# A change to a kernel

A Trainium2 kernel in raw Bass. Each change is traced through the code before it is run; then its result is given, and at the end why.

## The inputs

From the reference program:

~~~python
D_MODEL = 1024
BATCH = 1
SEQ = 256
DEPTH = 2
CONV_WIDTH = 512
CONV_GROUPS = 8
CONV_K = 3
MLA_HEADS = 8
MLA_Q_LORA = 256
MLA_KV_LORA = 128
MLA_NOPE = 64
MLA_ROPE = 32
MLA_V = 64
MLA_QK = MLA_NOPE + MLA_ROPE
ROPE_THETA = 10000.0
DIL_PATTERNS = ((128, 1), (512, 4), (2048, 16))
DIL_GROUPS = len(DIL_PATTERNS)
DIL_HEADS = 8
DIL_HEAD_DIM = 64
DIL_WIDTH = DIL_HEADS * DIL_HEAD_DIM
N_BRANCH = 3
Q_BLOCK = 128
EPS = 1e-6
SPLIT_SIZES = ((CONV_WIDTH,) * 4
               + (MLA_Q_LORA, MLA_KV_LORA, MLA_ROPE, MLA_HEADS * MLA_V)
               + (DIL_GROUPS * DIL_WIDTH,) * 3 + (DIL_WIDTH,)
               + (N_BRANCH * D_MODEL,))
SPLIT_POINTS = tuple(int(v) for v in np.cumsum(SPLIT_SIZES)[:-1])
N_IN = int(sum(SPLIT_SIZES))
DEPTH_2 = 1
CTX_LEN = 256
GRID_W = 64
HEAD_DIM = 64
GQA_HEADS = 8
GQA_KV_HEADS = 2
GQA_GROUP = GQA_HEADS // GQA_KV_HEADS
DIFF_HEADS = 4
DIFF_V_DIM = 2 * HEAD_DIM
MIX_WIDTH = GQA_HEADS * HEAD_DIM + DIFF_HEADS * DIFF_V_DIM
def setup_inputs(seed=0):
    out = dict(first_inputs(seed))
    for name, value in second_inputs(seed + 1).items():
        if name != "x":
            out[name + "_2"] = value
    return out
def setup_inputs(seed=0):
    import zlib
    import numpy as np
    out = dict(_drawn_inputs(seed))
    spreads = {}
    factors = {'conv_b': 3.55,
     'q_a_norm_g': 8.0,
     'kv_a_norm_g': 8.0,
     'mla_q_norm_g': 7.841,
     'mla_k_norm_g': 7.309,
     'dil_q_norm_g': 8.0,
     'dil_k_norm_g': 6.934,
     'g_attn_2': 4.295,
     'gqa_q_norm_2': 8.0,
     'gqa_k_norm_2': 8.0,
     'diff_subln_2': 22.935,
     'b_router_2': 42.808,
     'b_in_2': 52.11,
     'b_out_2': 64.0,
     'g_ffn_2': 7.562}
    for name, (base, spread) in spreads.items():
        noise = np.random.default_rng([zlib.crc32(name.encode()), seed]).standard_normal(out[name].shape)
        drawn = base * np.exp(spread * noise) if base else spread * noise
        out[name] = jnp.asarray(drawn.astype(out[name].dtype))
    for name, factor in factors.items():
        out[name] = (out[name] * factor).astype(out[name].dtype)
    return out
~~~

## The kernel

This version passes the check below. Parts that the changes do not touch are left out, as marked.

~~~python
from contextlib import ExitStack
import concourse.bass as bass
from concourse import mybir
F32 = mybir.dt.float32
F32R = mybir.dt.float32r
I32 = mybir.dt.int32
ALU = mybir.AluOpType
ACT = mybir.ActivationFunctionType
AX = mybir.AxisListType
P = 128
T = 256
TT = T // P
# ... lines 13 to 16 left out
W = 512
HALF = 64
MQK, MROPE, MHEADS = 96, 32, 8
GROUPS, DHEADS = 3, 8
NEXP = 32
# ... lines 22 to 25 left out
LRING = 2
PARTS = 3
# ... lines 28 to 30 left out
COL_AB, COL_AC, COL_AX, COL_AZ, COL_LORA = 0, 512, 1024, 1536, 2048
COL_BZ, COL_DQ, COL_DK, COL_DV, COL_CZ, COL_GATE = 2464, 2976, 4512, 6048, 7584, 8096
# ... lines 33 to 39 left out
UNITS = [("ada", None, (0,))]
HEAD = len(UNITS)
LATENT = [("mq", None, (h, t)) for h in range(2) for t in range(TT)]
LATENT += [("mkv", None, (h, t)) for h in range(2) for t in range(TT)]
LONG = [("lora", ())] + [(kind, (g,)) for kind in ("dq", "dk", "dv") for g in range(GROUPS)]
LONG += [("z", (0,)), ("z", (1,))]
for n_, (kind, who) in enumerate(LONG):
    UNITS += [(kind, n_, (*who, t)) for t in range(TT)]
    if n_ >= 2 and LATENT:
        UNITS.append(LATENT.pop(0))
    if n_ in ADA_AFTER:
        UNITS.append(("ada", None, (ADA_AFTER[n_],)))
PREP = len(UNITS)
# ... lines 53 to 61 stand in the diff
UNITS += [("out", 25 + n, (n, p)) for n in range(2) for p in range(2)]
NU = len(UNITS)
NT = 28
SPLIT = [(x[1], u) for u, x in enumerate(UNITS) if x[0] in ("lora", "dq", "dk", "dv", "z", "ac", "ax", "ab",
                                                            "az", "gate", "out") and x[2][-1] == 0
         or x[0] == "merge" and x[2][0] == 0]
NQ = 4 * len(SPLIT)
QUARTER = {u: 4 * i for i, (_, u) in enumerate(SPLIT)}
NQ_PREP, NQ_FILL, NQ_MERGED = QUARTER[PREP], QUARTER[FILL], QUARTER[MERGED]
assert NQ % PARTS == 0
# ... lines 72 to 79 left out
NORMED = [u for u, x in enumerate(UNITS) if x[0] in ("lora", "dq", "mq", "mkv", "dk")]
NN = len(NORMED)
MEANS = [[u] if UNITS[u][0] in ("mq", "mkv") else [u, u + 1] for u in NORMED
         if UNITS[u][0] in ("mq", "mkv") or UNITS[u][2][-1] == 0]
MEAN_OF = {u: i for i, us in enumerate(MEANS) for u in us}
NG = len(MEANS)
ZUNITS = [u for u, x in enumerate(UNITS) if x[0] in ("z", "az")]
TURN = {}
LONG_AT = [u for u in range(PREP) if u in QUARTER]
for n_, at_ in enumerate(LONG_AT):
# ... lines 90 to 94 left out
QN = 6
JOBS = [("mla", h) for h in range(0, MHEADS, 2)]
# ... lines 97 to 100 left out
for job in JOBS:
    n_ = 6 if job[0] == "dil" and job[2] == 1 else 3
    ROUNDS.append([[(w, c) for c in range(a, min(a + 2, n_)) for w in range(2)] for a in range(0, n_, 2)])
NR = sum(map(len, ROUNDS))
FIRST_ROUND = [sum(map(len, ROUNDS[:j])) for j in range(NJ + 1)]
STEPS = [[(0, 1), (2,)] if job[0] == "dil" and job[2] == 1 else [(0, 1, 2)] for job in JOBS]
FIRST_STEP = [sum(map(len, STEPS[:j])) for j in range(NJ + 1)]
QUARTERS = [3, 4] + [3] * (NJ - 1)
assert sum(QUARTERS) == NQ_FILL - NQ_PREP
# ... lines 110 to 116 stand in the diff
BUNITS = [("ka", 0, (t,)) for t in (2, 3, 0, 1)]
BUNITS += [("qa", 1, (t,)) for t in range(TT)]
BFIRST = len(BUNITS)
BCTX = next(u for u, x in enumerate(BUNITS) if x[0] == "ka" and x[2][0] < TT)
# ... lines 121 to 145 left out
for n_ in range(4):
# ... lines 147 to 169 left out
BLOCK_PARAMS = dict(b_ada=48, g_attn=DC, g_ffn=DC, g_final=DC, subln=1, gqa_q=HALF,
                    gqa_k=HALF, lam=4 * HALF, b_router=NEXP, w_router=DC * NEXP, slide=7 * 16 + P, low=DC)
CONSTS = dict(ident=P, cosm=2 * 32, sinm=2 * 32, mask=384, dist=GROUPS * 384, iota=2 * P,
              cosx=2 * 64, sinx=2 * 64, before=P, pick=2 * STACK, expert=3 * NEXP, start=3, job=MAXJOBS)
# ... lines 174 to 176 left out
        out[name] = (at, n)
        at += n
    return out, at
# ... lines 180 to 186 stand in the diff
          w_o, w_ada, w_qkv, w_o2, e_in, eb_in, e_out, eb_out, out, sizes=None, debug=None):
    PER = sizes or CHAINED
    with ExitStack() as ctx:
        def sb(name, shape, dt=F32):
            return ctx.enter_context(nc.sbuf_tensor(name, shape, dt))
        def sem(name):
            return ctx.enter_context(nc.semaphore(name))
# ... lines 194 to 198 left out
            w_lo = early("w_lo", [P, PARTS, 2, W], F32R)
            h_lo = early("h_lo", [P, DC, T], F32R)
        assert 2 * PARTS * 2 * W + DC * T <= (RING - LRING) * TILE
# ... lines 202 to 207 stand in the diff
        silu = sb("silu", [P, DC * 32 + SILU_AT])
        silu_cols = silu[:, SILU_AT:SILU_AT + DC * 32].rearrange("p (c n) -> p c n", n=32)[:, :, 0:2]
        mod = sb("mod", [P, 48, 2])
        par = sb("par", [P, LAYERS * NLP])
        layer_now = [0]
        x = sb("x", [P, DC, T])
# ... lines 214 to 226 left out
        space = sb("space", [P, 20888])
# ... lines 228 to 230 left out
        w_uq_sb = upper[:, 4 * W:4 * W + 2 * 768].rearrange("p (c n) -> p c n", c=2)
        w_ukv_sb = upper[:, 4 * W + 2 * 768:4 * W + 2 * 768 + D]
# ... lines 233 to 238 stand in the diff
        def take(*shape):
            n = 1
# ... lines 241 to 251 left out
        rs = take(16)
        varx, rsx = square[:, 0:T], square[:, T:2 * T]
        stat = take(2, 16)
        pair_probs = take(3 * 768)
        probs = pair_probs[:, 0:2 * 1024].rearrange("p (a n) -> p a n", a=2)
# ... lines 257 to 263 stand in the diff
        dqT = take(12, T)
        dkT = take(12, T)
        dv = take(TT, 3 * W)
        assert top[0] == LATENT_AT
        mqT = take(MHEADS, T)
        mkT = take(MHEADS, T)
        mv = take(TT, W)
        yB = take(4, T)
        yC = take(4, T)
        up = take(4, T + 2)
# ... lines 274 to 279 left out
        mtmp = square
# ... lines 281 to 341 left out
        gate = take(TT, NEXP)
# ... lines 343 to 371 left out
        def l_(name, i=0, n=None):
            a, m = LP[name]
            a += layer_now[0] * NLP
            return par[:, a + i:a + i + (n or m)]
# ... lines 376 to 383 left out
        bank = [ctx.enter_context(nc.psum_tensor(f"bank{i}", [P, W], F32)) for i in range(BANKS)]
        score = ctx.enter_context(nc.psum_tensor("score", [P, 2 * W], F32))
        flip = ctx.enter_context(nc.psum_tensor("flip", [P, W], F32))
# ... lines 387 to 405 left out
        unit_done = sem("unit_done")
# ... lines 407 to 410 left out
        flip_free = sem("flip_free")
        mixed_done = sem("mixed_done")
        rows_ready = sem("rows_ready")
# ... lines 414 to 420 stand in the diff
        qn_ready = sem("qn_ready")
        z_tanh = sem("z_tanh")
        masked = sem("masked")
# ... lines 424 to 429 stand in the diff
        bpar_loaded = sem("bpar_loaded")
        ctanh = sem("ctanh")
# ... lines 432 to 499 left out
        def free_of(u):
            return bank_free[BANK[u]]
        def freed(l, u):
            return l * sum(b == BANK[u] for b in BANK) + sum(b == BANK[u] for b in BANK[:u]) + 2
        def done(l, u):
            return (l + 1) * NU + u + 1
# ... lines 506 to 562 left out
        def block_sync(sp):
# ... lines 564 to 566 left out
            def block_tile(tl):
                src, a, width = {0: (w_qkv, W, 256), 1: (w_qkv, 0, W), 2: (w_qkv, 768, W), 3: (w_qkv, 1280, W), 4: (w_qkv, 1792, W),
# ... lines 569 to 572 left out
                sp.dma_start(ring[:, slot_, :].rearrange("p (c n) -> p c n", c=DC)[:, :, 0:width],
                             columns(src, a, width)).then_inc(landed[slot_], 16)
# ... lines 575 to 577 left out
            sp.wait_ge(unit_done, done(LAYERS - 1, NU - 1))
            block_tile(2)
            block_tile(3)
            sp.wait_ge(unit_done, bdone(BLAST[0]))
            block_tile(4)
            sp.wait_ge(unit_done, bdone(BLAST[2]))
            block_tile(6)
            def expert_tile(we, wo, j):
                if j < 4:
                    src = we.rearrange("(p j r) n -> p j (r n)", p=P, j=4)[:, j, :]
                else:
                    src = wo.rearrange("(b p a) n -> p b (a n)", p=P, b=2)[:, j - 4, :]
                sp.dma_start(ring[:, j, :], src).then_inc(mlanded[j], 16)
            def expert(e, m, first=0):
                we = e_in[bass.ds(e, 1)].rearrange("a k n -> (a k) n")
                wo = e_out[bass.ds(e, 1)].rearrange("a k n -> (a k) n")
                for j in range(first, MRING):
# ... lines 595 to 600 left out
                    sp.sem_inc(asked, 1)
# ... lines 602 to 605 left out
            sp.wait_ge(unit_done, bdone(BLAST[3]))
            block_tile(7)
            block_tile(5)
            sp.wait_ge(unit_done, bdone(BLAST[4]))
# ... lines 610 to 612 left out
            for tl in (11, 12):
                sp.wait_ge(unit_done, bdone(BLAST[{11: 7, 12: 8}[tl]]))
                block_tile(tl)
            sp.wait_ge(unit_done, bdone(BQKV - 1))
# ... lines 617 to 628 left out
            for j, last in ((4, BLAST[5]), (2, NBU - 1)):
                sp.wait_ge(unit_done, bdone(last))
# ... lines 631 to 662 left out
        def block_tensor(pe):
            pe.sem_inc(mused, 4)
            pe.sem_inc(scattered, 1)
# ... lines 666 to 676 left out
            def project(u, parts=(0, 1)):
                kind, _, who = BUNITS[u]
# ... lines 679 to 681 left out
                if kind == "ada":
                    ins = ada_rows(pe, b, w8, parts, who[0], 4)
                    if 1 in parts:
                        ins.then_inc(unit_done, 1)
# ... lines 686 to 692 left out
                for c in range(4 * parts[0], 4 * parts[-1] + 4):
# ... lines 694 to 701 left out
                    if c % 2 == 0:
                        pe.wait_ge((blo_done, values_low)[BSPLIT.index(tl)], c // 2 + 1)
# ... lines 704 to 709 left out
                if 1 in parts:
                    ins.then_inc(unit_done, 1)
# ... lines 712 to 758 left out
            def values(j):
# ... lines 760 to 762 left out
                for r, blocks in enumerate(BROUNDS[j]):
# ... lines 764 to 771 left out
                    for i, (w, c) in enumerate(blocks):
                        if kind == "gqa":
                            kv = hd // 4
# ... lines 775 to 1005 left out
        def block_scalar(act):
# ... lines 1007 to 1015 left out
            def evacuate_block(u):
                kind, _, who = BUNITS[u]
# ... lines 1018 to 1033 left out
            def unturn(u):
                kind, _, who = BUNITS[u]
# ... lines 1036 to 1040 left out
                act.activation(dst, v[:, 0:n, :], ACT.Copy,
                               scale=HALF ** -0.5 if kind in ("qa", "qb") else 1.0).then_inc(flip_free, 1)
# ... lines 1043 to 1097 left out
            for i in range(NBU - BQKV):
                act.wait_ge(x_turned, i + 1)
                for t in range(TT):
                    half = tok_place(t, i // 2)[:, (i % 2) * T:(i % 2 + 1) * T]
# ... lines 1102 to 1107 left out
            for q in range(2):
                for t in range(TT):
                    act.activation(hTM[:, t, :].rearrange("p (k a) -> p a k", k=DC)[:, q * HALF:(q + 1) * HALF, :],
                                   tok_place(t, q).rearrange("p (a k) -> p a k", k=DC), ACT.Copy,
                                   scale=tok_rs[:, t:t + 1]).then_inc(tok_in, 1)
# ... lines 1113 to 1118 left out
            def gathered(n, q):
                act.wait_ge(gathered_half, n)
                src = (flip[:, :], score[:, W:2 * W])[q]
# ... lines 1122 to 1160 left out
        def block_vector(dve, link, steps, base):
# ... lines 1162 to 1199 left out
            def evacuate_block(u):
                kind, _, who = BUNITS[u]
# ... lines 1202 to 1245 left out
                dve.sem_inc(bqn_ready, 1)
# ... lines 1247 to 1251 left out
            def low_stream(s_):
                dve.wait_ge(unit_done, bdone(2 * TT - 1 if s_ else BLAST[2]))
# ... lines 1254 to 1303 left out
            dve.sem_inc(bvar, 1)
# ... lines 1305 to 1309 left out
            for k in range(2):
                pair = mix[:, 4 + 2 * k:6 + 2 * k, :].rearrange("p a t -> p (a t)")
# ... lines 1312 to 1334 left out
            for u in range(BQKV, NBU):
                n, p = BUNITS[u][2]
                dve.wait_ge(unit_done, bdone(u))
# ... lines 1338 to 1384 left out
            for s_ in (glu_free, lin_free, eout_free):
                dve.sem_inc(s_, 1)
# ... lines 1387 to 1406 left out
            dve.tensor_scalar(gate_half, gate, 0.5, None, ALU.mult).then_inc(gate_in, 1)
# ... lines 1408 to 1414 left out
            src, s = cand0, 1
            k = 0
            while s < 96:
# ... lines 1418 to 1420 left out
                src, s, k = dst, 2 * s, k + 1
# ... lines 1422 to 1424 left out
            link(dve.tensor_tensor(jt, to(jshape, cand0), to(jshape, c_("job"), 2), ALU.is_equal))
# ... lines 1426 to 1432 left out
            dve.sem_inc(table_ready, 1)
# ... lines 1434 to 1509 left out
        def _(sp):
            sp.dma_start(turned[:, 0, 0:2 * DC], c_in).then_inc(c_loaded, 16)
            for half in range(2):
                sp.dma_start(x[:, 4 * half:4 * half + 4, :], xT[:, 4 * half:4 * half + 4, :]).then_inc(x_loaded[half], 16)
            sp.dma_start(par[:, :], layer_params.rearrange("p a n -> p (a n)")).then_inc(par_loaded, 16)
            def slot_free(l, n):
# ... lines 1516 to 1518 left out
                layer = l - 1 if n < LRING else l
                split = [u for tl, u in SPLIT if tl == m]
                if split:
                    sp.wait_ge(lo_done, split_count(layer, QUARTER[split[0]] + 3))
                else:
                    sp.wait_ge(unit_done, done(layer, max(u for u, x_ in enumerate(UNITS) if x_[1] == m)))
                sp.sem_inc(asked, 1)
            def tile(l, n, dst, src):
                slot_free(l, n)
                sp.dma_start(dst, src).then_inc(landed[n % LRING], 16)
            def slot(n):
                return ring[:, n % LRING, :].rearrange("p (c n) -> p c n", c=DC)
# ... lines 1531 to 1538 stand in the diff
                    elif l:
                        sp.wait_ge(free_of(MERGED - 1), freed(l - 1, MERGED - 1))
                    sp.sem_inc(asked, 1)
# ... lines 1542 to 1546 left out
                for n, a in enumerate(starts):
# ... lines 1548 to 1566 left out
                sp.sem_inc(landed[(NT - 1) % LRING], 16)
# ... lines 1568 to 1575 left out
        def _(pe):
            pe.sem_inc(unit_done, NU)
            pe.sem_inc(quarter_used, NUSED)
            def bank_left(l, u):
                pe.wait_ge(free_of(u), freed(l, u) - 1)
            def unit(l, u):
                kind, tl, who = UNITS[u]
# ... lines 1583 to 1585 left out
                if kind == "ada":
                    pe.wait_ge(ada_landed, l * (32 * ADAS) + 16 * (who[0] + 1))
                    ins = ada_rows(pe, b, ada_sb, (0, 1), who[0], STACK)
                elif kind == "mq":
                    half, t = who
# ... lines 1591 to 1594 left out
                elif kind == "mkv":
                    half, t = who
# ... lines 1597 to 1611 left out
                ins.then_inc(unit_done, 1)
            def quarter(l, u, q):
# ... lines 1614 to 1622 left out
                for who in range(2):
# ... lines 1624 to 1642 left out
                    if q == 3:
                        ins.then_inc(unit_done, 1)
                if q < 3:
                    ins.then_inc(quarter_used, 1)
            def turn(l, u):
                kind = UNITS[u][0]
                n = NORMED.index(u)
                pe.wait_ge(qn_ready, l * NN + n + 1)
                pe.wait_ge(flip_free, l * NTR + n + 1)
                src = qn[n % QN]
# ... lines 1653 to 1667 left out
            def scores(l, j, step):
                pe.wait_ge(score_free, l * NS + FIRST_STEP[j] + step + 2)
                job = JOBS[j]
# ... lines 1671 to 1687 left out
            def values(l, j):
                job = JOBS[j]
# ... lines 1690 to 1693 left out
                for r, blocks in enumerate(ROUNDS[j]):
                    fr = first_flip(j) + r
                    pe.wait_ge(flip_free, l * NTR + fr + 1)
# ... lines 1697 to 1700 left out
                    pe.wait_ge(flip_free, l * NTR + fr + 2)
                    pt = turned[:, (FIRST_ROUND[j] + r) % 2, :]
                    for i, (w, c) in enumerate(blocks):
                        half = slice(HALF * w, HALF * w + HALF)
# ... lines 1705 to 1730 left out
            for l in range(LAYERS):
# ... lines 1732 to 1735 left out
                for u in range(HEAD, PREP):
# ... lines 1737 to 1739 left out
                            if (u, q) in TURN:
                                turn(l, TURN[u, q])
                    elif u - 1 not in QUARTER:
# ... lines 1743 to 1749 stand in the diff
                pe.wait_ge(rows_ready, l + 1)
                for j in range(NJ + 1):
                    if j < NJ:
# ... lines 1753 to 1757 left out
                    if j == 0:
                        last = max(u for u in range(PREP) if BANK[u] == BANKS)
                        pe.wait_ge(free_of(last), freed(l, last))
# ... lines 1761 to 1773 left out
        def _(act):
            act.wait_ge(c_loaded, 16)
            act.sem_inc(flip_free, 1)
            act.activation(tanh_z[:, 0:2 * DC], turned[:, 0, 0:2 * DC], ACT.Tanh,
                           scale=0.5).then_inc(ctanh, 1)
            def squares_of(l, u, src, width):
                act.wait_ge(squares_used, l * NG + MEAN_OF[u] + 1)
                act.activation(square[:, 0:width], src, ACT.Square).then_inc(squares, 1)
            def squares_of_both(l, u, width):
                act.wait_ge(squares_used, l * NG + MEAN_OF[u] + 1)
                act.wait_ge(unit_done, done(l, u))
                act.activation(square2[:, 0, 0:width], bank_of(u)[:, 0:width], ACT.Square)
                act.wait_ge(unit_done, done(l, u + 1))
                act.activation(square2[:, 1, 0:width], bank_of(u + 1)[:, 0:width], ACT.Square).then_inc(squares, 1)
            def root(l, u):
                act.wait_ge(var_ready, l * NG + MEAN_OF[u] + 1)
                act.activation(rs, var, ACT.Sqrt).then_inc(rs_ready, 1)
            def unflip(l, n):
                kind, _, who = UNITS[NORMED[n]]
                act.wait_ge(flipped, l * NTR + n + 1)
# ... lines 1794 to 1800 left out
                elif kind in ("dq", "dk"):
                    g = who[0]
                    dst = (dqT if kind == "dq" else dkT)[:, 4 * g:4 * g + 4, cols]
                    ins = act.activation(dst, v[:, 0:4, :], ACT.Copy,
                                         scale=l_("dil_q" if kind == "dq" else "dil_k", g, 1))
                else:
                    half = who[0]
                    dst = (mqT if kind == "mq" else mkT)[0:MQK, 4 * half:4 * half + 4, cols]
                    ins = act.activation(dst, v[0:MQK, 0:4, :], ACT.Copy,
                                         scale=MQK ** -0.5 if kind == "mq" else 1.0)
                ins.then_inc(flip_free, 1)
            def evacuate(l, u):
                kind, _, who = UNITS[u]
                b = bank_of(u)
                if kind in ("merge", "out", "ac", "ax", "ab"):
                    return
                if kind == "ada":
                    if who[0] == STACK - 1:
                        act.wait_ge(unit_done, done(l, u))
# ... lines 1820 to 1827 stand in the diff
                    if who[-1] == 0:
                        squares_of_both(l, u, 384 if kind == "lora" else W)
                        root(l, u)
                    return
                act.wait_ge(unit_done, done(l, u))
                if kind == "mq":
                    squares_of(l, u, b[:, 0:384], 384)
                    root(l, u)
                elif kind == "dv":
                    g, t = who
# ... lines 1838 to 1846 stand in the diff
                        c = 4 * n + 2 * p + i
                        ins = act.activation(gates[:, c, :], b[:, i * T:(i + 1) * T], ACT.Tanh, scale=0.5,
                                             bias=l_("b_gate", c, 1))
                    ins.then_inc(free_of(u), 1)
# ... lines 1851 to 1863 left out
            def unflip_probs(l, j, r):
                rr = FIRST_ROUND[j] + r
                act.wait_ge(flipped, l * NTR + NN + rr + 1)
# ... lines 1867 to 1869 left out
                act.activation(turned[:, rr % 2, 0:n], flip[:, 0:n], ACT.Copy).then_inc(flip_free, 1)
            split = [0]
            def split_to(l, k_end):
                while split[0] < k_end:
                    k = split[0]
                    split[0] += 1
                    m, layer = (k - PARTS, l) if k >= PARTS else (k - PARTS + NQ, l - 1)
                    if NQ_FILL <= m < NQ_MERGED:
                        act.wait_ge(unit_done, done(layer, SPLIT[m // 4][1] + m % 4))
                    elif m % 4 == 3:
                        act.wait_ge(unit_done, done(layer, SPLIT[m // 4][1] + 1))
                    else:
                        act.wait_ge(quarter_used, used_count(layer, m))
# ... lines 1883 to 1887 left out
            def round_branch(l, br):
# ... lines 1889 to 1893 left out
                else:
                    act.wait_ge(unit_done, done(l, FILL - 1))
                    act.wait_ge(mixed_free, l * NM + NM + 1)
                act.activation(y_hi[br], (conv, yB, yC)[br], ACT.Copy).then_inc(y_rounded, 1)
            def stream_high(l, n, src):
                piece = slice(2 * (n % 4), 2 * (n % 4) + 2)
                act.wait_ge(stream_ready, l * 8 + n + 1)
                if n == 6:
                    act.wait_ge(unit_done, done(l, MERGED - 1))
                act.activation(h_hi[:, piece, :], src[:, piece, :], ACT.Copy).then_inc(stream_hi, 1)
            def squares_of_x(l, i):
                if l:
                    u = NU - 4 + i
                    act.wait_ge(free_of(u), freed(l - 1, u))
# ... lines 1908 to 1910 left out
                act.activation(squares_x[:, piece, :], x[:, piece, :], ACT.Square).then_inc(squared, 1)
# ... lines 1912 to 1916 left out
            for l in range(LAYERS):
# ... lines 1918 to 1963 left out
                for i in range(4):
                    if l == LAYERS - 1 and i == 2 and debug != "layers":
                        act.wait_ge(bpar_loaded, 32)
                        act.activation(ctx_squares, ctx_x, ACT.Square).then_inc(bsquared, 1)
                    squares_of_x(l + 1, i)
            if debug != "layers":
                block_scalar(act)
# ... lines 1971 to 1978 stand in the diff
            if debug != "layers":
                tl = BSPLIT[1]
# ... lines 1981 to 1985 left out
        def _(dve):
            steps = [0]
            base = [0]
            def link(ins):
                steps[0] += 1
                ins.then_inc(chain, 1)
                dve.wait_ge(chain, base[0] + steps[0])
            dve.memset(ones, 1.0).then_inc(ones_ready, 1)
            for s in (score_free, mixed_free, squares_used, *bank_free):
                dve.sem_inc(s, 1)
# ... lines 1996 to 2007 left out
            dve.sem_inc(par_ready, 1)
# ... lines 2009 to 2012 left out
            def heads(v, n):
                return v.rearrange("p (a b) -> p a b", b=n)
# ... lines 2015 to 2029 left out
            def gained_tables():
                dve.wait_ge(bpar_loaded, 32)
                for kind, name in (("qa", "gqa_q"), ("ka", "gqa_k")):
# ... lines 2033 to 2036 left out
                    for hf in range(2):
                        dst, src = (x_.rearrange("p t (ax n) -> p t ax n", ax=2)[:, :, :, 16 * hf:16 * hf + 16]
# ... lines 2039 to 2042 left out
            def low_branch(l, n, br):
                dve.wait_ge(y_rounded, l * 3 + n + 1)
                dve.tensor_tensor(y_lo[br], (conv, yB, yC)[br], y_hi[br], ALU.subtract).then_inc(y_ready, 1)
            def normalize(l, u):
                kind, _, who = UNITS[u]
                n = NORMED.index(u)
                t = who[-1]
                b = bank_of(u)
# ... lines 2051 to 2063 stand in the diff
                    r = 8
                else:
                    dve.wait_ge(squares, l * NG + g + 1)
                    if kind == "lora":
                        link(dve.tensor_reduce(ssum[:, 0:16:8], square2[:, :, 0:256], AX.X, ALU.add))
                        dve.tensor_reduce(ssum[:, 1:16:8], square2[:, :, 256:384], AX.X, ALU.add).then_inc(squares_used, 1)
                        dve.wait_ge(squares_used, l * NG + g + 2)
                        link(mean(var[:, 0:16:8], ssum[:, 0:16:8], 256))
                        mean(var[:, 1:16:8], ssum[:, 1:16:8], 128).then_inc(var_ready, 1)
                    else:
                        a, w = (16, HALF) if kind in ("dq", "dk") else (4, MQK)
                        src = square2.rearrange("p a (b n) -> p (a b) n", n=w) if a == 16 else heads(square[:, 0:a * w], w)
# ... lines 2076 to 2081 stand in the diff
                    dve.wait_ge(flipped, l * NTR + n - QN + 1)
                if kind == "lora":
                    link(dve.tensor_copy(kpe[:, t, :], b[:, 384:416]))
                    link(dve.tensor_scalar(q[:, 0:256], b[:, 0:256], rs[:, r:r + 1], None, ALU.mult))
                    dve.tensor_scalar(q[:, 256:384], b[:, 256:384], rs[:, r + 1:r + 2], None,
                                      ALU.mult).then_inc(free_of(u), 1)
                    dve.wait_ge(free_of(u), freed(l, u))
                    dve.sem_inc(qn_ready, 1)
                elif kind in ("dq", "dk"):
                    link(dve.tensor_tensor(heads(q, HALF), heads(b[:, :], HALF),
                                           rs[:, r:r + 8].unsqueeze(2).broadcast_to([P, 8, HALF]), ALU.mult))
# ... lines 2093 to 2103 stand in the diff
                    sn = c_("sinm")[:, t * 32:(t + 1) * 32].rearrange("p (a two n) -> p a two n", a=1, two=2)
                    rotate(qh[:, :, HALF:MQK].rearrange("p a (two n) -> p a two n", two=2), cs, sn,
                           MROPE).then_inc(qn_ready, 1)
            def evacuate(l, u):
                kind, _, who = UNITS[u]
                if kind in ("dv", "gate", "ada"):
                    return
                b = bank_of(u)
                free = free_of(u)
                if u in NORMED:
                    normalize(l, u)
                    return
                p = who[0] if kind == "merge" else who[-1]
                pair = slice(2 * p, 2 * p + 2)
                both = heads(b[:, :], T)
                if kind in ("z", "az"):
                    dve.wait_ge(z_tanh, l * len(ZUNITS) + ZUNITS.index(u) + 1)
# ... lines 2121 to 2127 stand in the diff
                elif kind == "ax":
# ... lines 2129 to 2138 stand in the diff
                                                   in1=conv[:, pair, :], op0=ALU.mult, op1=ALU.mult)
                    if p == 1:
                        ins.then_inc(conv_ready, 1)
                    else:
                        link(ins)
                elif kind == "merge":
                    br = who[1]
                    gsl = gates[:, DC * br + 2 * p:DC * br + 2 * p + 2, :]
                    total = heads((score[:, 0:W], score[:, W:2 * W], flip[:, :], mixed[:, :])[p], T)
# ... lines 2148 to 2150 left out
                    dve.wait_ge(free, freed(l, u))
                    if br:
                        link(dve.tensor_tensor(total if br == 1 else merged_x[:, pair, :], total, heads(mtmp, T),
                                               ALU.add))
                    if br == 2:
                        dve.sem_inc(stream_ready, 1)
                        if p:
                            stream_low(l, 3 + p, merged_x)
                        if p == 3:
                            stream_low(l, 7, merged_x)
                elif kind == "out":
# ... lines 2162 to 2177 stand in the diff
                dve.wait_ge(scored, l * NS + k + 2)
                pr, st = probs_of(j), stat[:, j % 2, :]
                both = score.rearrange("p (w n) -> p w n", w=2)
                if job[0] == "mla":
                    dve.tensor_tensor(pr, both[:, :, 0:384], c_("mask").unsqueeze(1).broadcast_to([P, 2, 384]),
# ... lines 2183 to 2220 left out
            def gated(l, j):
                job = JOBS[j]
# ... lines 2223 to 2229 left out
            for l in range(LAYERS):
# ... lines 2231 to 2249 left out
                for j in range(NJ + 1):
# ... lines 2251 to 2260 left out
                    else:
                        dve.wait_ge(mixed_done, l * NM + 1)
                        dve.tensor_copy(mod[:, l * 4 * ADAS:(l + 1) * 4 * ADAS, :].rearrange("p (s m) b -> p s m b", m=2),
                                        mixed[:, 0:8 * ADAS].rearrange("p (m s b) -> p s m b", m=2, b=2)
# ... lines 2265 to 2272 stand in the diff
                dve.wait_ge(free_of(FILL - 1), freed(l, FILL - 1))
                dve.wait_ge(free_of(FILL - 2), freed(l, FILL - 2))
                for u in range(FILL, NU):
                    if l == LAYERS - 1 and u == NU - 2 and debug != "layers":
                        gained_tables()
                    evacuate(l, u)
                assert steps[0] == PER["layer"], steps[0]
            if debug != "layers":
                steps[0] += start + (LAYERS - 1) * PER["layer"]
# ... lines 2282 to 2357 left out
def kernel(**inputs):
    import numpy as np
# ... lines 2360 to 2366 stand in the diff
    build(nc, *args, out)
    r = run_bass_kernel_spmd(nc, [{f"{name}_dram": a for name, a in arrays.items()}], core_ids=[0])
    got = r.results[0]["out_0_dram"]
    return np.ascontiguousarray(np.moveaxis(got, (0, 1, 2), (2, 1, 0)).reshape(1, T, D))
~~~

## The check

Each version is built for the chip and then run in the instruction-level simulator with its race detector on. The run must end, and the outputs must be finite and agree with the reference within bounds. A version can fail by a data race, a semaphore race, a deadlock, NaN or inf, wrong values, a read of memory that it has not written, or a refusal by the build. The simulator fills memory that was never written with NaN and refuses most reads of bytes that still belong to an earlier tile. The race detector takes semaphore waits and drains, with what follows from them, as order. Queue order serves between TensorE's matmuls and transposes, except in the row-tile case below; on another engine it does not order a compute instruction's write after an earlier compute instruction's read, whatever the distance. It also counts as data races, when nothing orders them, two engines on one PSUM bank and 32-partition quadrant, reads included; two matmuls from different row tiles of one tiling mode into one bank and quadrant; and two Pool instructions in which different Q7 cores both read or both write the same 16 partitions, the cores being counted from each operand's start partition. A wait on an engine's compute instruction covers its earlier compute instructions. Most reads of SBUF or PSUM bytes last written under another tensor's name are refused, padding included.

## Change 1, to the kernel above

~~~diff
--- before.py
+++ after.py
@@ -53,9 +53,10 @@
 UNITS += [("ac", 12, (p,)) for p in range(2)]
 UNITS += [("ax", 13, (p,)) for p in range(2)]
 UNITS += [("gate", 14, (0, p)) for p in range(2)]
-UNITS += [("ab", 15, (p,)) for p in range(2)]
-UNITS += [("az", 16, (p,)) for p in range(2)]
-UNITS += [("gate", 16 + n, (n, p)) for n in range(1, 6) for p in range(2)]
+UNITS += [("gate", 15, (1, p)) for p in range(2)]
+UNITS += [("ab", 16, (p,)) for p in range(2)]
+UNITS += [("az", 17, (p,)) for p in range(2)]
+UNITS += [("gate", 16 + n, (n, p)) for n in range(2, 6) for p in range(2)]
 FILL = len(UNITS)
 UNITS += [("merge", 22 + b, (p, b)) for b in range(3) for p in range(4)]
 MERGED = len(UNITS)
@@ -110,7 +111,11 @@
 assert all(QUARTERS[j + 1] >= len(ROUNDS[j]) for j in range(NJ))
 DONE_IN = [[PREP + u for u in range(FILL - PREP)
             if sum(QUARTERS[:s]) < 4 * (u // 2) + 4 <= sum(QUARTERS[:s + 1])] for s in range(NJ + 1)]
-assert PREP + 2 in DONE_IN[2] and PREP + 6 in DONE_IN[4] and PREP + 8 in DONE_IN[6]
+assert PREP + 2 in DONE_IN[2] and PREP + 8 in DONE_IN[6] and PREP + 10 in DONE_IN[7]
+TAP_OPS = 6
+TAPS = {}
+for n_ in range(2 * TAP_OPS):
+    TAPS.setdefault(NQ_PREP + 15 + 8 * n_ // (2 * TAP_OPS), []).append(n_)
 NM = NJ + 1
 NTR = NN + NR
 NS = FIRST_STEP[NJ] + 1
@@ -180,7 +185,7 @@
 LP, NLP = places(LAYER_PARAMS)
 BP, NBP = places(BLOCK_PARAMS)
 CP, NCP = places(CONSTS)
-CHAINED = dict(layer=111, pair=2, job=2)
+CHAINED = dict(layer=91, pair=2, job=2)
 def slope(g, h):
     return 2.0 ** (-8.0 * (g * DHEADS + h + 1) / (GROUPS * DHEADS))
 def build(nc, c_in, xT, ctxT, consts, layer_params, block_params, w_in, w_uq, w_ukv, w_out_a, w_out_b, w_out_c,
@@ -202,6 +207,7 @@
         with nc.sbuf_tensor("ring_rounded", [P, MRING, TILE], F32R) as ring_r:
             pass
         ring = sb("ring", [P, MRING, TILE])
+        beside = sb("beside", [P, 3 * W])
         cst = sb("cst", [P, NCP])
         ones = sb("ones", [P, P])[:]
         SILU_AT = 2 * STACK - 2
@@ -233,6 +239,8 @@
         ada_sb = upper[:, 4608:4608 + DC * T].rearrange("p (c n) -> p c n", c=DC)
         conv = upper[:, 6144:7168].rearrange("p (c t) -> p c t", t=T)
         tanh_z = upper[:, 7168:7680]
+        tanh_of = (tanh_z, beside[:, 0:W])
+        shifted = beside[:, W:3 * W].rearrange("p (a n) -> p a n", a=2)
         square = upper[:, 7680:8192]
         square2 = upper[:, 7168:8192].rearrange("p (a n) -> p a n", a=2)
         top = [0]
@@ -257,7 +265,6 @@
         turned = take(2, W)
         cvec = turned[:, 0, 0:2 * DC].rearrange("p (c b) -> p c b", b=2)
         rope = probs[:, 0, :].rearrange("p (a n) -> p a n", a=2)
-        mc = probs[:, 0, P:P + 4 * MQK].rearrange("p (a n) -> p a n", a=4)
         cT = probs[:, 1, 0:3 * T].rearrange("p (a n) -> p a n", a=3)
         phase0 = top[0]
         kpe = take(TT, MROPE)
@@ -414,7 +421,6 @@
         mixed_free = sem("mixed_free")
         squares = sem("squares")
         squares_used = sem("squares_used")
-        copied = sem("copied")
         var_ready = sem("var_ready")
         rs_ready = sem("rs_ready")
         rsx_ready = sem("rsx_ready")
@@ -424,6 +430,7 @@
         exped = sem("exped")
         probs_ready = sem("probs_ready")
         conv_ready = sem("conv_ready")
+        tapped = sem("tapped")
         chain = sem("chain")
         stored = sem("stored")
         asked = sem("asked")
@@ -1531,8 +1538,8 @@
             for l in range(LAYERS):
                 wl = w_in[bass.ds(l, 1)].rearrange("a k n -> (a k) n")
                 starts = [COL_LORA] + [a + g * W for a in (COL_DQ, COL_DK, COL_DV) for g in range(GROUPS)]
-                starts += [COL_BZ, COL_CZ, COL_AC, COL_AX, COL_GATE, COL_AB, COL_AZ]
-                starts += [COL_GATE + i * W for i in range(1, 6)]
+                starts += [COL_BZ, COL_CZ, COL_AC, COL_AX, COL_GATE, COL_GATE + W, COL_AB, COL_AZ]
+                starts += [COL_GATE + i * W for i in range(2, 6)]
                 def ada_half(n, l):
                     if n:
                         sp.wait_ge(unit_done, done(l, UNITS.index(("ada", None, (n - 1,)))))
@@ -1743,7 +1750,8 @@
                         if UNITS[u][0] == "mq" and UNITS[u][2] == (0, 0):
                             pe.wait_ge(flip_free, l * NTR + 2 + 1)
                         unit(l, u)
-                pe.wait_ge(flip_free, l * NTR + NN + 1)
+                half_turned = max(n for n, u in enumerate(NORMED) if UNITS[u][0] == "mkv" and UNITS[u][2][0] == 0)
+                pe.wait_ge(flip_free, l * NTR + half_turned + 2)
                 taken[0] = 0
                 last = max(u for u in range(PREP) if BANK[u] == BANKS + 1)
                 pe.wait_ge(free_of(last), freed(l, last))
@@ -1820,8 +1828,14 @@
                         act.activation(modrow, b, ACT.Copy).then_inc(rows_ready, 1)
                     return
                 if kind == "mkv":
-                    act.wait_ge(copied, l * 4 + [x for x in range(NU) if UNITS[x][0] == "mkv"].index(u) + 1)
-                    squares_of(l, u, mc.rearrange("p a b -> p (a b)"), 384)
+                    t = who[-1]
+                    act.wait_ge(squares_used, l * NG + MEAN_OF[u] + 1)
+                    act.wait_ge(unit_done, done(l, u))
+                    by_head = square[:, 0:384].rearrange("p (a n) -> p a n", n=MQK)
+                    act.activation(by_head[:, :, 0:HALF], b[:, :].rearrange("p (a n) -> p a n", n=P)[:, :, 0:HALF],
+                                   ACT.Square)
+                    act.activation(by_head[:, :, HALF:MQK], kpe[:, t:t + 1, :].broadcast_to([P, 4, MROPE]),
+                                   ACT.Square).then_inc(squares, 1)
                     root(l, u)
                     return
                 if kind in ("lora", "dq", "dk"):
@@ -1838,9 +1852,9 @@
                     act.activation(dv[:, t, g * W:(g + 1) * W], b[:, :], ACT.Copy).then_inc(free_of(u), 1)
                 elif kind in ("z", "az"):
                     z = ZUNITS.index(u)
-                    if z:
-                        act.wait_ge(free_of(ZUNITS[z - 1]), freed(l, ZUNITS[z - 1]))
-                    act.activation(tanh_z, b[:, :], ACT.Tanh, scale=0.5).then_inc(z_tanh, 1)
+                    if z >= 2:
+                        act.wait_ge(free_of(ZUNITS[z - 2]), freed(l, ZUNITS[z - 2]))
+                    act.activation(tanh_of[z % 2], b[:, :], ACT.Tanh, scale=0.5).then_inc(z_tanh, 1)
                 elif kind == "gate":
                     n, p = who
                     for i in range(2):
@@ -1971,8 +1985,32 @@
         @block.gpsimd
         def _(pool):
             pool.sem_inc(lo_done, NQ)
+            def tap_step(l, p, n):
+                layer_now[0] = l
+                pair = slice(2 * p, 2 * p + 2)
+                so_far = (2 * l + p) * TAP_OPS
+                if n < 2:
+                    c = 2 * p + n
+                    u = UNITS.index(("ax", 13, (p,)))
+                    pool.wait_ge(free_of(u), freed(l, u))
+                    ins = pool.tensor_scalar(conv[:, c, :], up[:, c, 0:T], l_("conv_w", c, 1), l_("conv_b", c, 1),
+                                             ALU.mult, ALU.add)
+                elif n < 4:
+                    tap = n - 1
+                    if p:
+                        pool.wait_ge(tapped, 2 * l * TAP_OPS + TAP_OPS)
+                    weights = l_("conv_w", 4 * tap + 2 * p, 2).unsqueeze(2).broadcast_to([P, 2, T])
+                    ins = pool.tensor_tensor(shifted[:, tap - 1, :].rearrange("p (c t) -> p c t", t=T),
+                                             up[:, pair, tap:tap + T], weights, ALU.mult)
+                else:
+                    pool.wait_ge(tapped, so_far + n)
+                    ins = pool.tensor_tensor(conv[:, pair, :], conv[:, pair, :],
+                                             shifted[:, n - 4, :].rearrange("p (c t) -> p c t", t=T), ALU.add)
+                ins.then_inc(tapped, 1)
             for l in range(LAYERS):
                 for k in range(NQ):
+                    for n in TAPS.get(k, ()):
+                        tap_step(l, n // TAP_OPS, n % TAP_OPS)
                     pool.wait_ge(hi_done, l * NQ + k + 1)
                     pool.tensor_tensor(split_part(w_lo, k), raw_part(k), split_part(w_hi, k),
                                        ALU.subtract).then_inc(lo_done, 1)
@@ -2051,13 +2089,7 @@
                 q = qn[n % QN]
                 if kind == "mkv":
                     half = who[0]
-                    dve.wait_ge(unit_done, done(l, u))
                     kv = heads(b[:, :], P)
-                    mch = mc[:, :, :]
-                    dve.tensor_copy(mch[:, :, 0:HALF], kv[:, :, 0:HALF])
-                    dve.tensor_copy(mch[:, :, HALF:MQK], kpe[:, t:t + 1, :].broadcast_to([P, 4, MROPE])).then_inc(copied, 1)
-                    dve.tensor_copy(heads(mv[:, t, half * 256:(half + 1) * 256], HALF),
-                                    kv[:, :, HALF:P]).then_inc(free_of(u), 1)
                 g = MEAN_OF[u]
                 r = 0
                 if u != MEANS[g][0]:
@@ -2076,6 +2108,8 @@
                         dve.tensor_reduce(ssum[:, 0:a], src, AX.X, ALU.add).then_inc(squares_used, 1)
                         dve.wait_ge(squares_used, l * NG + g + 2)
                         mean(var[:, 0:a], ssum[:, 0:a], w).then_inc(var_ready, 1)
+                        if kind == "mkv":
+                            dve.tensor_copy(heads(mv[:, t, half * 256:(half + 1) * 256], HALF), kv[:, :, HALF:P])
                     dve.wait_ge(rs_ready, l * NG + g + 1)
                     link(dve.reciprocal(rs, rs))
                 if n >= QN:
@@ -2093,11 +2127,17 @@
                     dve.sem_inc(free_of(u), 1)
                     dve.sem_inc(qn_ready, 1)
                 else:
-                    src = heads(b[:, 0:384], MQK) if kind == "mq" else mc[:, :, :]
                     qh = heads(q[:, 0:384], MQK)
-                    link(dve.tensor_tensor(qh, src, rs[:, 0:4].unsqueeze(2).broadcast_to([P, 4, MQK]), ALU.mult))
                     if kind == "mq":
-                        dve.sem_inc(free_of(u), 1)
+                        dve.tensor_tensor(qh, heads(b[:, 0:384], MQK), rs[:, 0:4].unsqueeze(2).broadcast_to([P, 4, MQK]),
+                                          ALU.mult).then_inc(free_of(u), 1)
+                    else:
+                        dve.tensor_tensor(qh[:, :, HALF:MQK], kpe[:, t:t + 1, :].broadcast_to([P, 4, MROPE]),
+                                          rs[:, 0:4].unsqueeze(2).broadcast_to([P, 4, MROPE]), ALU.mult)
+                        dve.tensor_tensor(qh[:, :, 0:HALF], kv[:, :, 0:HALF],
+                                          rs[:, 0:4].unsqueeze(2).broadcast_to([P, 4, HALF]),
+                                          ALU.mult).then_inc(free_of(u), 1)
+                    dve.wait_ge(free_of(u), freed(l, u))
                     g = l_("mla_q" if kind == "mq" else "mla_k").unsqueeze(1).broadcast_to([P, 4, MQK])
                     link(dve.tensor_tensor(qh, qh, g, ALU.mult))
                     cs = c_("cosm")[:, t * 32:(t + 1) * 32].rearrange("p (a two n) -> p a two n", a=1, two=2)
@@ -2121,7 +2161,7 @@
                 else:
                     dve.wait_ge(unit_done, done(l, u))
                 if kind == "z":
-                    dve.scalar_tensor_tensor(out=(yB, yC)[who[0]][:, pair, :], in0=heads(tanh_z, T), scalar=1.0,
+                    dve.scalar_tensor_tensor(out=(yB, yC)[who[0]][:, pair, :], in0=heads(tanh_of[ZUNITS.index(u) % 2], T), scalar=1.0,
                                              in1=both, op0=ALU.add, op1=ALU.mult).then_inc(free, 1)
                 elif kind == "ac":
                     dve.tensor_copy(conv[:, pair, :], both).then_inc(free, 1)
@@ -2129,10 +2169,11 @@
                     dve.wait_ge(free_of(u - 2), freed(l, u - 2))
                     dve.tensor_tensor(up[:, pair, 2:T + 2], conv[:, pair, :], both, ALU.mult).then_inc(free, 1)
                 elif kind == "ab":
+                    dve.wait_ge(tapped, (2 * l + p + 1) * TAP_OPS)
                     dve.tensor_tensor(conv[:, pair, :], conv[:, pair, :], both, ALU.mult).then_inc(free, 1)
                 elif kind == "az":
                     dve.wait_ge(free_of(u - 2), freed(l, u - 2))
-                    dve.scalar_tensor_tensor(out=heads(mtmp, T), in0=heads(tanh_z, T), scalar=1.0,
+                    dve.scalar_tensor_tensor(out=heads(mtmp, T), in0=heads(tanh_of[ZUNITS.index(u) % 2], T), scalar=1.0,
                                              in1=both, op0=ALU.add, op1=ALU.mult).then_inc(free, 1)
                     dve.wait_ge(free, freed(l, u))
                     ins = dve.scalar_tensor_tensor(out=conv[:, pair, :], in0=heads(mtmp, T), scalar=0.5,
@@ -2162,16 +2203,6 @@
                     c = 4 * who[0] + 2 * p
                     dve.scalar_tensor_tensor(out=x[:, c:c + 2, :], in0=both, scalar=0.5, in1=x[:, c:c + 2, :],
                                              op0=ALU.mult, op1=ALU.add).then_inc(free, 1)
-            def convolve(l, p):
-                u = UNITS.index(("ax", 13, (p,)))
-                dve.wait_ge(free_of(u), freed(l, u))
-                for c in range(2 * p, 2 * p + 2):
-                    link(dve.tensor_scalar(conv[:, c, :], up[:, c, 0:T], l_("conv_w", c, 1),
-                                           l_("conv_b", c, 1), ALU.mult, ALU.add))
-                    for tap in (1, 2):
-                        link(dve.scalar_tensor_tensor(out=conv[:, c, :], in0=up[:, c, tap:tap + T],
-                                                      scalar=l_("conv_w", 4 * tap + c, 1), in1=conv[:, c, :],
-                                                      op0=ALU.mult, op1=ALU.add))
             def mask(l, j, step):
                 job = JOBS[j]
                 k = FIRST_STEP[j] + step
@@ -2265,8 +2296,6 @@
                                         ).then_inc(mixed_free, 1)
                     if j in (7, 10):
                         low_branch(l, 0 if j == 7 else 1, 1 if j == 7 else 0)
-                    if j in (3, 4):
-                        convolve(l, j - 3)
                 low_branch(l, 2, 2)
                 for u in DONE_IN[NJ]:
                     evacuate(l, u)
@@ -2360,7 +2389,7 @@
     from concourse import bacc
     from concourse.bass_utils import run_bass_kernel_spmd
     arrays = arrange(inputs)
-    nc = bacc.Bacc("TRN2", target_bir_lowering=False, num_devices=1)
+    nc = bacc.Bacc("TRN2", target_bir_lowering=False, num_devices=1, dynamic_dma_scratch_size=256)
     args = [nc.dram_tensor(f"{name}_dram", a.shape, mybir.dt.from_np(a.dtype), kind="ExternalInput").ap()
             for name, a in arrays.items()]
     out = nc.dram_tensor("out_0_dram", (P, DC, T), F32, kind="ExternalOutput").ap()
~~~

### Trace

1. The diff in order.
 - UNITS: gate(1,p) moves to tile 15, ab to tile 16, az to tile 17.
 - DONE_IN assert, plus a new TAPS map of 12 Pool ops over split indices.
 - CHAINED layer 111 → 91.
 - New SBUF tensor `beside` [P,1536], cut into a second tanh buffer and `shifted`; `mc` and semaphore `copied` go, `tapped` comes.
 - SP column `starts` reordered.
 - The PE's wait before scoring is weakened.
 - ACT mkv squares read PSUM and kpe directly; tanh is double buffered.
 - Pool gets `tap_step`.
 - DVE: mkv/mq normalize rewritten, z/ab/az adapted, `convolve` removed.
 - `dynamic_dma_scratch_size=256`.

2. Tile order. `starts` is LORA (0), nine of dq/dk/dv (1–9), BZ 10, CZ 11, AC 12, AX 13, GATE 14, GATE+W 15, AB 16, AZ 17, GATE+2W 18. This matches UNITS: gate n≥2 uses tile 16+n, so n=2 gives 18 and n=5 gives 21; merge starts at 22. The relative waits hold: az is PREP+10 and `free_of(u - 2)` is ab at PREP+8; ax still follows ac by two.

3. DONE_IN. Prefix sums of QUARTERS are 3, 7, 10, 13, 16, 19, 22, 25. ax ends at 8, step 2; gate(1) at 16, step 4; ab at 20, step 6; az at 24, step 7. The asserts hold. Whether `gates` columns 4–7, now written in step 4 and not step 7, share bytes with something live depends on a left-out allocation; gate(0), whose place is unchanged, is already written in step 3.

4. Chain count. `convolve` linked 3 ops × 2 columns × 2 pairs = 12. The old mq/mkv multiply was linked for 4+4 units = 8. New lines add no link, and 111 − 20 = 91.

5. Space. `beside` adds 6144 bytes per partition. The scratch setting goes to 256; if it previously took the 16 KiB carveout that the Trainium skill's SBUF page describes, about 15.75 KiB comes back. The printed lines issue their DMAs from SP, so a small software-descriptor scratch is not seen to be used. Any DMA on Pool would be in left-out lines.

6. Tap schedule. Offsets 8n//12 for n=0..11 are 0,0,1,2,2,3,4,4,5,6,6,7, so the ops precede splits NQ_PREP+15 to +22. Does the Pool stall forever at 15? It waits for `free_of(ax)`, incremented by DVE after step 2, needing only quarters up to 9. Splits up to 14 have been issued by then, so it can move.

7. Does ab close a cycle? ab p=1 waits `tapped` = 12, whose last op precedes split 22. Pool must have finished split 21, needing hi 21, whose buffer reuse needs quarter 18 used by PE (step 5). PE step 6 covers quarters 19–21 and needs lo 21 anyway. DVE work of step 6 is by construction allowed to depend on quarters through 21, so this adds no later dependency. The position of ACT's `split_to` calls is left out; the bound fits DONE_IN's rule.

8. Pool internals, pair 0 of layer 0. Ops 0,1 write conv[0], conv[1] after `free_of(ax 0)`, so DVE's read of conv and write of up are complete. Ops 2,3 write shifted[0], shifted[1]. Op 4 waits tapped 4 and adds shifted[0]; op 5 waits 5 and adds shifted[1]. Pair 1 reuses shifted after waiting 2·l·6+6 = 6, closing the write after read. Layer 1 pair 0 has no such wait: is shifted still being read? Its first op waits for DVE's layer-1 ax, and that DVE earlier waited tapped 12 at layer 0's ab. Ordered.

9. Cross-core hazard. The GPSIMD page of the Trainium skill warns that consecutive Pool instructions are no barrier between cores. All operands cover partitions 0–127 from 0, so each core touches its own 16, and dependent ops wait on `tapped` besides. Everything is SBUF; the multiply takes a step-0 weight view, which names valid par columns 4·tap+2p. Values are w0·x+b, then two adds, the same sums as before.

10. Does Pool see par and up's two padding columns as written? The padding's first write lies in left-out lines; DVE's `par_ready` signal precedes any ax evacuation. The old convolution read the same bytes on DVE; if DVE is their writer or had waited for it, Pool inherits that through `free_of(ax)`. Python's `layer_now` is set on every tap, so the column base is right.

11. ACT mkv. It waits squares_used and unit_done, then writes 4×64 squares from PSUM and 4×32 from kpe into disjoint parts of square[0:384]. kpe: DVE links the copy before lora's qn_ready; PE's turn waits on that, and ACT unflips lora and sees mkv's unit_done later. Ordered. The second activation's increment covers the first.

12. DVE mkv. The removed unit_done wait is replaced through `squares`, since ACT had waited unit_done and finished reading the bank. The mv copy reads the bank while ACT does Sqrt on SBUF, so that pair has no bank conflict. free_of is incremented only at the last multiply; the earlier reads and mv copy are covered. `wait_ge(free_of(u), freed(l, u))` then orders the in-place gain multiply after both qh pieces, and serves mq too.

13. tanh buffers. z indices 0–5 alternate. z=2 waits z=0 freed, z=3 waits z=1, az 4 and 5 likewise; the DVE readers use the same parity. z=0 overwrites square2's first half as before; mkv's squares_used wait precedes it, after all dk reductions. In layer 1, z=1 follows az 1 of layer 0 through conv's consumers.

14. PE's weaker wait. LATENT ends mkv(0,1), mkv(1,0), mkv(1,1). Could a score read an unfinished mkT, or mask overwrite `rope` (inside probs) early? Jobs 0 and 1 use heads 0–3, half 0, finished at half_turned+2. values(0) waits flip_free of at least NN+1; if job 2 is scored after it, as the loop over j suggests, half 1 is complete. Each visible turn waits qn_ready on PE; since the old wait for all NN unflips stood here, all turns precede it, so `scored` implies the last rotation is done.

15. No certain fault is found. Left-out aliasing of `gates` and ACT's split placement remain possible trouble. The riskiest new access is Pool's in-place conv work beside DVE's ab multiply, closed by `dve.wait_ge(tapped, (2 * l + p + 1) * TAP_OPS)`. The forecast is a pass.

Verdict before the run: it passes the check (chance of passing: 76 in 100).

### Result

The version passed the check. It also gave the right result on a Trainium2 chip.

## Why change 1 passed

A near version failed with a data race:

~~~text
PsumBankConflict: PSUM bank conflict (core 0): DVE READ(score) and the earlier Activation READ(score) both use PSUM bank 5, partitions 0-31, and nothing orders them: the earlier instruction is Activation instruction #90 and engine DVE is only synchronized with Activation instructions through #88.
Prior Instruction I-8475 : ACT Activation wait:S[unit_done]>=99 out=[dt.float32@ring_set+24064:[[24576, 128], [96, 4], [1, 64]]] in=[dt.float32@score_set+512:[[1024, 128], [128, 4], [1, 64]], 0, 1, 0] func=ActivationFunctionType.Square 
[cut]
~~~

From that version to this one:

~~~diff
--- before.py
+++ after.py
@@ -2090,7 +2090,5 @@
                 if kind == "mkv":
                     half = who[0]
-                    dve.wait_ge(unit_done, done(l, u))
                     kv = heads(b[:, :], P)
-                    dve.tensor_copy(heads(mv[:, t, half * 256:(half + 1) * 256], HALF), kv[:, :, HALF:P])
                 g = MEAN_OF[u]
                 r = 0
@@ -2111,4 +2109,6 @@
                         dve.wait_ge(squares_used, l * NG + g + 2)
                         mean(var[:, 0:a], ssum[:, 0:a], w).then_inc(var_ready, 1)
+                        if kind == "mkv":
+                            dve.tensor_copy(heads(mv[:, t, half * 256:(half + 1) * 256], HALF), kv[:, :, HALF:P])
                     dve.wait_ge(rs_ready, l * NG + g + 1)
                     link(dve.reciprocal(rs, rs))
~~~

The easiest place to break is the mkv unit's PSUM bank, which two engines now read. Before change 1 only DVE read it: it copied into `mc`, and ACT squared `mc` after `copied`. After it, ACT squares `b` directly, and DVE still copies the values into `mv` from that bank.

The near version kept `dve.wait_ge(unit_done, done(l, u))` and issued the `mv` copy straight after. The matmul's completion releases both engines, and nothing puts ACT's square before that copy. The message names ACT's Square, reading `score` as `[128, 4], [1, 64]` from offset 512 and waiting `unit_done` >= 99, against an unordered DVE read of `score`. The DVE instruction is cut from the message; it is likely the `mv` copy. The two read different columns, but the check's rule counts two engines in one bank and quadrant, reads included; the Trainium skill's PSUM page says reads against reads collide on the chip too.

In the passing version `dve.wait_ge(squares, l * NG + g + 1)` stands before the moved copy. `squares` is incremented by ACT's second square, and a wait on a compute instruction covers that engine's earlier compute instructions, so both squares are finished. ACT's next work for the unit, `act.activation(rs, var, ACT.Sqrt)`, reads SBUF. The bank is released only by the later multiply's `then_inc(free_of(u), 1)`, which also covers the copy.

The trace in hindsight. The forecast was right. Step 12 decided it: the wait on `squares` replaces the one on `unit_done`, and the copy meets only a Sqrt on SBUF. Step 15 names Pool's work on `conv` as the riskiest access; that order is closed as stated, but the near run's fault lay in step 12's lines. Recounted: 12 + 8 = 20 links gone, 111 − 20 = 91; taps precede splits +15 to +22; `half_turned` is NN − 3.

Steps 3 (place of `gates`), 7 (place of `split_to`), 10 (padding of `up`) and 14 (job order, `first_flip`) rested partly on left-out lines. The simulator pass settles them for that check, and the chip run gave the right result.

To carry over. When a change makes a second engine read a PSUM operand directly instead of an SBUF copy, look for a completion wait between the two engines' reads of that bank; both waiting on the matmul orders neither read against the other.
